# A change to a kernel

A Trainium2 kernel in Tile. Each change is traced through the code before it is run; then its result is given, and at the end why.

## The inputs

From the reference program:

~~~python
D_MODEL = 1024
BATCH = 1
SEQ = 128
DEPTH = 2
DEC_BATCH = 1
DEC_SEQ = 512
PAST_LEN = 128
GRID_W = 64
HEAD_DIM = 64
A_HEADS = 8
A_DK = HEAD_DIM
A_DV = HEAD_DIM
A_W = A_HEADS * A_DV
CONV_K = 5
CHUNK = 64
B_HEADS = 8
B_KV = 2
C_HEADS = 8
C_KV = 2
WINDOW = 128
QBLOCK = 128
D_FF = 4 * D_MODEL
ROPE_THETA = 10000.0
EPS = 1e-6
IN_SIZES = (3 * A_W, A_W, 2 * A_HEADS, 2 * A_HEADS,
            B_HEADS * HEAD_DIM, B_KV * HEAD_DIM, B_KV * HEAD_DIM,
            C_HEADS * HEAD_DIM, C_KV * HEAD_DIM, C_KV * HEAD_DIM, 3 * D_MODEL)
IN_COLS = sum(IN_SIZES)
kernel_name = "hybrid_flow_prefix_gdn_gqa_swa"
~~~

The reference program's inputs, by name, type and shape:

~~~text
x_prompt: float32 [1, 128, 1024]
x_sample: float32 [1, 512, 1024]
cache_k_glob: float32 [1, 2, 128, 2, 64]
cache_v_glob: float32 [1, 2, 128, 2, 64]
cache_k_win: float32 [1, 2, 128, 2, 64]
cache_v_win: float32 [1, 2, 128, 2, 64]
state_delta: float32 [1, 2, 2, 8, 64, 64]
c: float32 [1, 1024]
c_ctx: float32 [1024]
w_mod: float32 [2, 1024, 6144]
b_mod: float32 [2, 6144]
ln1: float32 [2, 1024]
ln2: float32 [2, 1024]
w_in: float32 [2, 1024, 6688]
conv_qkv: float32 [2, 5, 1536]
a_log: float32 [2, 2, 8]
dt_bias: float32 [2, 2, 8]
a_norm: float32 [2, 64]
qk_norm: float32 [2, 4, 64]
sink: float32 [2, 8]
w_br_a: float32 [2, 512, 1024]
w_br_b: float32 [2, 512, 1024]
w_br_c: float32 [2, 512, 1024]
w_o: float32 [2, 1024, 1024]
w_ff1: float32 [2, 1024, 4096]
w_ff2: float32 [2, 4096, 1024]
~~~

## The kernel

This version passes the check below. Parts that the changes do not touch are left out, as marked.

~~~python
from contextlib import ExitStack
import numpy as np
import concourse.bass as bass
import concourse.tile as tile
from concourse import mybir
from concourse._compat import with_exitstack
F32 = mybir.dt.float32
F32R = mybir.dt.float32r
BF16 = mybir.dt.bfloat16
U32 = mybir.dt.uint32
AF = mybir.ActivationFunctionType
ALU = mybir.AluOpType
AX = mybir.AxisListType
P = 128
DM = 1024
NT = 640
NL = 512
HALF = 320
DEPTH = 2
DFF = 4096
KC = 8
EPS = 1e-6
NEG = -1e30
C_ID, C_TRF, C_TRB, C_ONE, C_T64, C_I64, C_SEL, C_QM = 0, 128, 256, 384, 512, 640, 704, 706
C_N = 708
M_GDN, M_BND, M_N = 0, 192, 448
R_ALOG, R_DT, R_QKN, R_SNK = 0, 16, 32, 288
R_N = 296
SLOT = (0, 1, 3, 4, 5)
S_CACHE = 2
A_LN = [2.0 / (2 * i + 1) for i in range(9)]
def bc(ap, axis, n):
    a = ap.unsqueeze(axis)
    shape = list(a.shape)
    shape[axis] = n
    return a.broadcast_to(shape)
def seq(*gens):
    for g in gens:
        yield from g
def pipe(gens, depth):
    gens, active = list(gens), []
    while gens or active:
        while gens and len(active) < depth:
            active.append(gens.pop(0))
        for g in list(active):
            try:
                next(g)
            except StopIteration:
                active.remove(g)
        yield
def weave(*gens):
    active = list(gens)
    while active:
        live = False
        for g in list(active):
            try:
                live |= next(g) is None
            except StopIteration:
                active.remove(g)
        if not live:
            return
@with_exitstack
def kernel_body(ctx: ExitStack, tc: tile.TileContext, d: dict, dbg: dict | None = None):
    nc = tc.nc
    PE, ACT, DVE, POOL = nc.tensor, nc.scalar, nc.vector, nc.gpsimd
    def pool(name, side="left", bufs=1):
        return tc.tile_pool(name=name, bufs=bufs, side=side, reuse_waits="tile")
    cp = ctx.enter_context(tc.tile_pool(name="cp", bufs=1))
    wp = ctx.enter_context(tc.tile_pool(name="wp", bufs=3))
    psum = {}
    def psum_phase(name, **tags):
        if psum:
            psum["stk"].close()
        psum["stk"] = ExitStack()
        psum["pool"] = psum["stk"].enter_context(
            tc.tile_pool(name=name, bufs=1, space=bass.MemoryType.PSUM, reuse_waits="tile"))
        psum["tags"] = tags
    ctx.callback(lambda: psum["stk"].close())
    dp = ctx.enter_context(tc.tile_pool(name="dp", bufs=1, space=bass.MemoryType.DRAM))
    def dump(name, ap):
        if dbg is not None and name in dbg:
            nc.sync.dma_start(out=dbg[name], in_=ap)
    def bank(shape, tag="m", dt=F32):
        return psum["pool"].tile(shape, dt, name=tag, tag=tag, bufs=psum["tags"][tag])
    tt = DVE.tensor_tensor
    stt = DVE.scalar_tensor_tensor
    ts = DVE.tensor_scalar
    ptt = POOL.tensor_tensor
    MUL, ADD, SUB = ALU.mult, ALU.add, ALU.subtract
    cst = cp.tile([P, C_N], F32, name="cst")
    nc.sync.dma_start(out=cst, in_=d["cst"])
    ident = cst[:, C_ID:C_ID + P]
# ... lines 93 to 98 left out
    identb = cp.tile([P, P], BF16, name="identb")
    DVE.tensor_copy(identb, ident)
    mraw = wp.tile([P, M_N], F32, name="wraw", tag="wraw", bufs=3)
    nc.sync.dma_start(out=mraw, in_=d["msk"])
    mskb = cp.tile([P, 3, 64], BF16, name="mskb")
    DVE.tensor_copy(mskb, mraw[:, M_GDN:M_GDN + 192].rearrange("p (d i) -> p d i", d=3))
    bandb = cp.tile([P, 2, P], BF16, name="bandb")
    DVE.tensor_copy(bandb, mraw[:, M_BND:M_BND + 256].rearrange("p (d i) -> p d i", d=2))
    ones1 = cp.tile([P, 1], F32, name="ones1")
    DVE.memset(ones1, 1.0)
    mhalf = cp.tile([P, 16], F32, name="mhalf")
    DVE.memset(mhalf, -0.5)
    def low():
        return tc.high_priority(offset=-4000)
    def split(hi, lo, src, lo_eng=None):
        ACT.copy(hi, src)
        (lo_eng or DVE).tensor_tensor(out=lo, in0=src, in1=hi.bitcast(F32), op=SUB)
    def load_w(src, pl, bufs, lo_eng=None):
        n, c = src.shape[1], src.shape[2]
        raw = wp.tile([P, n, c], F32, name="wraw", tag="wraw", bufs=3)
        wh = pl.tile([P, n, c], F32R, name="wh", tag="wh", bufs=bufs)
        wl = pl.tile([P, n, c], F32R, name="wl", tag="wl", bufs=bufs)
        nc.sync.dma_start(out=raw, in_=src)
        split(wh, wl, raw, lo_eng or POOL)
        return wh, wl
    def mm3(ps, wh, wl, xh, xl, first, last):
        PE.matmul(ps, lhsT=wh, rhs=xh, start=first, stop=False)
        PE.matmul(ps, lhsT=wh, rhs=xl, start=False, stop=False)
        PE.matmul(ps, lhsT=wl, rhs=xh, start=False, stop=last)
    def wcols(w, n, a=0, b=P):
        return [w[0][:, k, a:b] for k in range(n)], [w[1][:, k, a:b] for k in range(n)]
    def gemm_fm(w, xh, xl, half, tag="gm"):
        wh, wl = w
        ps = bank([P, HALF], tag)
        s = slice(half * HALF, half * HALF + HALF)
        n = len(wh)
        for k in range(n):
            mm3(ps, wh[k], wl[k], xh[:, k, s], xl[:, k, s], k == 0, k == n - 1)
        return ps
    def powm(out, in_):
        ptt(out=out, in0=in_, in1=mhalf[:, :in_.shape[1]], op=ALU.pow)
    def tanh_half(out, in_):
        ACT.activation(out, in_, AF.Tanh, scale=0.5)
    cc = cp.tile([P, KC, 2], F32, name="cc")
    nc.sync.dma_start(out=cc, in_=d["cc"])
    cth = cp.tile([P, KC, 2], F32, name="cth")
    tanh_half(cth, cc)
    csil = cp.tile([P, KC, 32], F32, name="csil")
    POOL.memset(csil, 0.0)
    stt(out=cth, in0=cth, scalar=1.0, in1=cc, op0=ADD, op1=MUL)
    ts(out=csil[:, :, 0:2], in0=cth, scalar1=0.5, scalar2=None, op0=MUL)
    lay = []
    for l in range(DEPTH):
        L = {}
        L["mod"] = cp.tile([P, 48, 2], F32, name=f"mod{l}")
        L["A"] = cp.tile([P, 2, KC, 2], F32, name=f"A{l}")
        L["g1h"] = cp.tile([P, KC, 2], F32, name=f"g1h{l}")
        lay.append(L)
    def mod_unit(l, u):
        L = lay[l]
        ps = bank([P, P], "m")
        for k2 in range(4):
            raw = wp.tile([P, 2, 512], F32, name="wraw", tag="wraw", bufs=3)
# ... lines 162 to 166 left out
        sb = wp.tile([P, P], F32, name="modsb", tag="modsb", bufs=2)
        ACT.copy(sb, ps)
        pt = bank([P, 4, 32], "m")
# ... lines 170 to 179 left out
    SEGS = {0: [(0, HALF, 0)], 1: [(HALF, NL, 0), (NL, NT, 1)]}
    GRPS = {0: [(0, 128), (128, 256), (256, 320)], 1: [(320, 384), (384, 512), (512, 640)]}
    def norm(l, n, half, x, hh, hl, npool):
        L = lay[l]
        t0, t1 = half * HALF, half * HALF + HALF
        sh = L["mod"][:, (0 if n == 0 else 24):(8 if n == 0 else 32)]
        acc = npool.tile([P, HALF], F32, name="nacc", tag="nacc", bufs=2)
        for k in range(KC):
            if k == 0:
                ACT.activation(acc, x[:, k, t0:t1], AF.Square)
            else:
                sq = npool.tile([P, HALF], F32, name="nsq", tag="nsq", bufs=2)
# ... lines 192 to 194 left out
        var = npool.tile([P, 3], F32, name="nvar", tag="nvar", bufs=2)
# ... lines 196 to 200 left out
        rstd = npool.tile([P, 3], F32, name="nrstd", tag="nrstd", bufs=2)
        powm(rstd, var)
        pb = bank([P, HALF], "m")
# ... lines 204 to 206 left out
        for k in range(KC):
            tmp = npool.tile([P, HALF], F32, name="ntmp", tag="ntmp", bufs=3)
# ... lines 209 to 214 left out
    x_spill = dp.tile([P, KC, NT], F32, name="x_spill")
    a_spill = dp.tile([4, P, NT], F32, name="a_spill")
    t_spill = dp.tile([6, 5, P, 256], F32, name="t_spill")
    g_spill = dp.tile([24, P, NT], F32, name="g_spill")
    hp_ = ctx.enter_context(tc.tile_pool(name="hp", bufs=1, side="right"))
    xpool = ExitStack()
    xp = xpool.enter_context(pool("xp0", "right"))
    x = xp.tile([P, KC, NT], F32, name="x")
    for half in range(2):
        s = slice(half * HALF, half * HALF + HALF)
        nc.sync.dma_start(out=x[:, :, s], in_=d["xT"][:, :, s])
    def load_params(l, names):
        shapes = {"b_mod": [P, 48], "ln": [P, 2, KC], "rows": [P, R_N], "conv": [P, 12, 5], "an": [P, 1]}
        for n in names:
            lay[l][n] = cp.tile(shapes[n], F32, name=f"{n}{l}", tag=n, bufs=1 if n == "rows" else 2)
            nc.sync.dma_start(out=lay[l][n], in_=d[n][l])
    psum_phase("ps_in", gm=2, m=4)
    for l in range(DEPTH):
        L = lay[l]
# ... lines 234 to 238 left out
        hh = hp_.tile([P, KC, NT], F32R, name="hh", tag="hh")
        hl = hp_.tile([P, KC, NT], F32R, name="hl", tag="hl")
# ... lines 241 to 249 left out
        row = L["rows"]
        def gemm_tm(pieces, t, ps):
            sl = slice(t * P, t * P + P)
            for k in range(KC):
                w = pieces[k // 4]
                PE.matmul(ps, lhsT=hh[:, k, sl], rhs=w[0][:, k % 4], start=(k == 0), stop=False)
                PE.matmul(ps, lhsT=hl[:, k, sl], rhs=w[0][:, k % 4], start=False, stop=False)
                PE.matmul(ps, lhsT=hh[:, k, sl], rhs=w[1][:, k % 4], start=False, stop=(k == KC - 1))
        WB, NG = 3, 8
        FS = (0.1, 0.1, 0.1, 0.1, 0.3)
        PD, QD, NBD, NLB = 2, 2, 2, 5
        GB = dict(cb=1, fraw=2, fgt=1, tm=NLB, gss=2, grs=2, sv=4, Y=2, kgb=2, qeg=2, r2=2, gi=2, gsq=2, kq=2, rm=2, rlb=2, ee=2, wm=5, bb=5, qe=5, op=5)
# ... lines 262 to 264 left out
        def gtile(shape, tag, dt=F32):
            return gp.tile(shape, dt, name=tag, tag=tag, bufs=GB.get(tag, 1))
# ... lines 267 to 290 left out
        def tm_unit(blk):
            pieces = [load_w(d["w_tm"][l, blk, i], gp, WB) for i in range(2)]
            for t in range(5):
                ps = bank([P, 256], "gm")
                with low():
                    gemm_tm(pieces, t, ps)
                raw = gtile([P, 256], "fraw")
                ACT.copy(raw, ps)
                nc.sync.dma_start(out=t_spill[blk, t], in_=raw)
        def gate_unit(j):
            w = wcols(load_w(d["w_fm"][l, 16 + j], gp, WB), KC)
            gt = gtile([P, NT], "fgt")
            for half in range(2):
                s = slice(half * HALF, half * HALF + HALF)
                with low():
                    ps = gemm_fm(w, hh, hl, half)
                tanh_half(gt[:, s], ps)
            nc.sync.dma_start(out=g_spill[j], in_=gt)
# ... lines 309 to 318 left out
        def filler(n):
            while True:
                fill(n / total)
                yield True
        def fill(share):
            credit[0] += share * total
            while units and credit[0] >= units[0][0] - 1e-6:
                n, f, a = units.pop(0)
                credit[0] -= n
                f(*a)
# ... lines 329 to 340 left out
        X = gtile([P, 2, 2, 5, 8], "ee")
        bar = ba.rearrange("p t (a d h) -> p a d t h", a=2, d=2)
        ts(out=X[:, 0], in0=bar[:, 0], scalar1=-1.0, scalar2=None, op0=MUL)
# ... lines 344 to 346 left out
        sa, su, sz, s2 = (gtile([P, 160], n) for n in ("kgb", "qeg", "kq", "gi"))
# ... lines 348 to 351 left out
        ts(out=sa, in0=su, scalar1=2.0, scalar2=None, op0=ADD)
        DVE.reciprocal(out=sa, in_=sa)
        tt(out=sz, in0=su, in1=sa, op=MUL)
        tt(out=s2, in0=sz, in1=sz, op=MUL)
        ts(out=sa, in0=s2, scalar1=A_LN[8], scalar2=None, op0=MUL)
        for i in range(7, 0, -1):
            stt(out=sa, in0=sa, scalar=A_LN[i], in1=s2, op0=ADD, op1=MUL)
        stt(out=sa, in0=sa, scalar=2.0, in1=sz, op0=ADD, op1=MUL)
        stt(out=spf, in0=Xf, scalar=0.0, in1=sa, op0=ALU.max, op1=ADD)
# ... lines 361 to 363 left out
        ts(out=lnb, in0=sp[:, 0], scalar1=-1.0, scalar2=None, op0=MUL)
# ... lines 365 to 381 left out
        ts(out=c3[:, 2], in0=gc[:, 1], scalar1=-1.0, scalar2=None, op0=MUL)
# ... lines 383 to 393 left out
        ts(out=neg, in0=neg, scalar1=-1.0, scalar2=None, op0=MUL)
# ... lines 395 to 399 left out
        def gdn_prep(hp, t, sk, stg, out):
# ... lines 401 to 450 left out
            LB, AB = lbd[ix], abd[ix]
# ... lines 452 to 464 left out
        def gdn_solve(stg, out):
            W = gtile([P, 32, 32], "sv")
            XX = gtile([P, 32, 32], "sv")
# ... lines 468 to 478 left out
            da = gtile([P, 32, 32], "sv")
            db = gtile([P, 32, 32], "sv")
# ... lines 481 to 484 left out
        def gdn_post(hp, t, pr, da, db, res):
# ... lines 486 to 505 left out
            Y = gtile([P, 4, P], "Y")
# ... lines 507 to 527 left out
            def yv(u):
                return Y[:, u, 0:64]
            def yw(u):
                return Y[:, u, 64:128]
# ... lines 532 to 574 left out
        def gdn_scan(hp, post, oh):
            H = gtile([P, 10, 2, 64], "H")
# ... lines 577 to 582 left out
            def step(cf, cb_, of, ob):
                ps = bank([P, 2, 64], "m")
                for h in range(2):
                    for dd, c in ((0, cf), (1, cb_)):
                        s = slice(64 * dd, 64 * dd + 64)
                        PE.matmul(ps[s, h], lhsT=post[c // 2]["wm"][s, c % 2, h], rhs=H[s, c, h],
                                  start=True, stop=True)
                for dd, c, o in ((0, cf, of), (1, cb_, ob)):
                    s = slice(64 * dd, 64 * dd + 64)
                    tt(out=o[s], in0=ps[s], in1=post[c // 2]["bb"][s, c % 2], op=ADD)
# ... lines 593 to 608 left out
        def gdn_out(hp, oh):
# ... lines 610 to 633 left out
            yield
            pb = bank([P, 4, P], "m")
            pb2 = bank([P, P], "m")
            for t in range(5):
                for h in range(2):
                    o = slice(64 * h, 64 * h + 64)
                    PE.matmul(pb[o, t] if t < 4 else pb2[o], lhsT=rv[:, t, h:h + 1].broadcast_to([P, 64]), rhs=ident,
                              start=True, stop=True)
            yield
            tt(out=zz[:, 0:NL], in0=zz[:, 0:NL], in1=pb.rearrange("p t i -> p (t i)"), op=MUL)
            tt(out=zz[:, NL:NT], in0=zz[:, NL:NT], in1=pb2, op=MUL)
            nc.sync.dma_start(out=a_spill[hp], in_=zz)
        lbd = [gtile([P, 2, P], f"lbd{i}") for i in range(NLB)]
        dbd = [gtile([P, 2, P], f"dbd{i}") for i in range(2 * NBD)]
        abd = [gtile([P, 4, P], f"abd{i}") for i in range(NLB)]
        for z in lbd + dbd + abd:
            POOL.memset(z, 0.0)
        def new_stg():
            stg = gtile([P, 32, 32], "sv")
            POOL.memset(stg[:, 20:32], 0.0)
            return stg
        stg, prep, dab = new_stg(), {}, []
        weave(seq(pipe([gdn_prep(0, t, sk, stg, prep) for t in range(5)], PD), gdn_solve(stg, dab)), filler(FS[0]))
        for hp in range(4):
            post, nprep, ndab = {}, {}, []
            oh = gtile([P, NT], "oh")
            a_chain = seq(pipe([gdn_post(hp, t, prep[t], *dab, post) for t in range(5)], QD), gdn_scan(hp, post, oh),
                          gdn_out(hp, oh))
            b_chain = seq()
            if hp < 3:
                sk, stg = gtile([P, 3, 642], "sk"), new_stg()
                b_chain = seq(gdn_feat(hp + 1, sk),
                              pipe([gdn_prep(hp + 1, t, sk, stg, nprep) for t in range(5)], PD),
                              gdn_solve(stg, ndab))
            weave(a_chain, b_chain, filler(FS[hp + 1]))
            prep, dab = nprep, ndab
        fill(1.0)
# ... lines 671 to 673 left out
        ya = yp.tile([P, 4, NT], F32, name="ya", tag="ya")
        nc.sync.dma_start(out=ya, in_=a_spill.rearrange("c p t -> p c t"))
        dump(f"ya{l}", ya)
        bp = ystk.enter_context(pool(f"bp{l}", "right"))
        psum_phase(f"ps_at{l}", gm=2, s2=1, m=4)
        at_ = ExitStack()
        ap = at_.enter_context(pool(f"at{l}", "left"))
        def atile(shape, tag, bufs=1, dt=F32):
            return ap.tile(shape, dt, name=tag, tag=tag, bufs=bufs)
        def qk_norm(raw, nh, t, TA, TB, wrow):
            sq = atile([P, nh, 64], "aq")
            ACT.activation(sq, raw, AF.Square)
            ss = atile([P, nh], "as", 2)
            DVE.tensor_reduce(out=ss, in_=sq, axis=AX.X, op=ADD)
            POOL.tensor_scalar(out=ss, in0=ss, scalar1=1.0 / 64, scalar2=EPS, op0=MUL, op1=ADD)
            rs = atile([P, nh], "ar", 2)
            powm(rs, ss)
            t1 = atile([P, nh, 64], "at1", 2)
            if t < 4:
                t2 = atile([P, nh, 64], "at2")
                tt(out=t1, in0=raw, in1=bc(TA[:, t], 1, nh), op=MUL)
                for e in range(2):
                    ptt(out=t2[:, :, 32 * e:32 * e + 32], in0=raw[:, :, 32 - 32 * e:64 - 32 * e],
                        in1=bc(TB[:, t, 32 * e:32 * e + 32], 1, nh), op=MUL)
                ptt(out=t1, in0=t1, in1=t2, op=ADD)
            else:
                tt(out=t1, in0=raw, in1=bc(wrow, 1, nh), op=MUL)
            tt(out=t1, in0=t1, in1=bc(rs, 2, 64), op=MUL)
            return t1
        def k_store(kf, slot, KT):
            st = atile([P, 2, 2, 2, 64], "kst", 1, F32R)
            ACT.copy(st[:, :, 0], bc(kf, 2, 2))
            tt(out=st[:, :, 1], in0=bc(kf, 2, 2), in1=st[:, :, 0].bitcast(F32), op=SUB)
            pt = bank([P, 4, P], "m")
            sv = st.bitcast(F32).rearrange("p k a r e -> p (k a) (r e)")
            for i in range(4):
                PE.transpose(pt[:, i], sv[:, i], ident)
            ACT.copy(KT[:, :, :, slot * P:slot * P + P], pt.rearrange("p (k a) j -> p k a j", k=2))
        def v_store(vf, slot, VT):
            ACT.copy(VT[:, slot, :, 64:128], vf)
            tt(out=VT[:, slot, :, 0:64], in0=vf, in1=VT[:, slot, :, 64:128].bitcast(F32), op=SUB)
        rope = atile([P, 2, 4, 64], "rope")
        nc.sync.dma_start(out=rope.rearrange("p a t e -> p (a t e)"), in_=d["rope"])
        cosT, sinT = rope[:, 0], rope[:, 1]
        def attention(m, yt):
            qn = row[:, R_QKN:R_QKN + 256].rearrange("p (n e) -> p n e", n=4)
            tabs = []
            for i in range(2):
                TA = atile([P, 4, 64], f"TA{i}")
                TB = atile([P, 4, 64], f"TB{i}")
                w = qn[:, 2 * m + i]
                ptt(out=TA, in0=cosT, in1=bc(w, 1, 4), op=MUL)
                for e in range(2):
                    ptt(out=TB[:, :, 32 * e:32 * e + 32], in0=sinT[:, :, 32 * e:32 * e + 32],
                        in1=bc(w[:, 32 - 32 * e:64 - 32 * e], 1, 4), op=MUL)
                tabs.append((TA, TB, w))
            if m == 1:
                nsink = atile([P, 8], "nsink")
                ts(out=nsink, in0=row[:, R_SNK:R_SNK + 8], scalar1=-1.0, scalar2=None, op0=MUL)
            KT = atile([P, 2, 2, 768], "KT", 1, F32R)
            VT = atile([P, 6, 2, P], "VT", 1, F32R)
            okv = (d["o_kg"], d["o_vg"]) if m == 0 else (d["o_kw"], d["o_vw"])
            ckv = ("ck", "cv") if m == 0 else ("wk", "wv")
            kc_ = atile([P, 2, 64], "kc")
            vc_ = atile([P, 2, 64], "vc")
            nc.sync.dma_start(out=kc_, in_=d[ckv[0]][l])
            nc.sync.dma_start(out=vc_, in_=d[ckv[1]][l])
            k_store(kc_, S_CACHE, KT)
            v_store(vc_, S_CACHE, VT)
            for t in range(5):
                raw = atile([P, 4, 64], "raw", 3)
                nc.sync.dma_start(out=raw.rearrange("p h e -> p (h e)"), in_=t_spill[m * 3, t])
                kf = qk_norm(raw[:, 0:2], 2, t, *tabs[1])
                k_store(kf, SLOT[t], KT)
                v_store(raw[:, 2:4], SLOT[t], VT)
                if t == 4:
                    nc.sync.dma_start(out=okv[0][l], in_=kf)
                    nc.sync.dma_start(out=okv[1][l], in_=raw[:, 2:4])
            for kv in range(2):
                QT = atile([P, 5, 4, P], "QT", 1, F32R)
                for t in range(5):
                    raw = atile([P, 4, 64], "raw", 3)
                    nc.sync.dma_start(out=raw.rearrange("p h e -> p (h e)"), in_=t_spill[m * 3 + 1 + kv, t])
                    qf = qk_norm(raw, 4, t, *tabs[0])
                    st = atile([P, 4, 2, 64], "kst", 1, F32R)
                    split(st[:, :, 0], st[:, :, 1], qf)
                    pt = bank([P, 4, P], "m")
                    sv = st.bitcast(F32).rearrange("p h a e -> p h (a e)")
                    for i in range(4):
                        PE.transpose(pt[:, i], sv[:, i], ident)
                    DVE.tensor_copy(QT[:, t], pt)
                for t in range(5):
                    for hq in range(2):
                        attend(m, kv, t, hq, QT, KT, VT, yt, nsink if m == 1 else None)
        def attend(m, kv, t, hq, QT, KT, VT, yt, nsink):
            if t == 4:
                slots, mk = [5], []
            elif m == 0:
                slots, mk = [0, 1, 2, 3, 4], []
            else:
                slots = [[0, 1, 2], [0, 1, 2, 3], [1, 2, 3, 4], [2, 3, 4]][t]
                mk = [[(1, 1)], [(0, 0), (3, 1)], [(1, 0), (4, 1)], [(3, 0)]][t]
            n = len(slots) * P
            k0 = slots[0] * P
            g0 = kv * 4 + hq * 2
            nb = atile([P, 2], "nb", 2)
            den = atile([P, 2], "den", 2)
            pr = []
            for h in range(2):
                ps = bank([P, 2, 512], "s2")
                if n > 512:
                    pv = ps[:, :, 0:HALF]
                    parts = [(ps[:, i, 0:HALF], k0 + i * HALF, HALF) for i in range(2)]
                else:
                    pv = ps[:, 0, 0:n]
                    parts = [(pv, k0, n)]
                for o, a, w in parts:
                    PE.matmul(o, lhsT=QT[:, t, hq * 2 + h], rhs=KT[:, kv, 0, a:a + w], start=True, stop=False)
                    PE.matmul(o, lhsT=QT[:, t, hq * 2 + h], rhs=KT[:, kv, 1, a:a + w], start=False, stop=not mk)
                for i, (sl, bi) in enumerate(mk):
                    c = (sl - slots[0]) * P
                    PE.matmul(pv[:, c:c + P], lhsT=identb, rhs=bandb[:, bi], start=False, stop=(i == len(mk) - 1))
                mx = atile([P, 1], "mx", 3)
                DVE.tensor_reduce(out=mx, in_=pv, axis=AX.XY if n > 512 else AX.X, op=ALU.max)
                if m == 0:
                    ts(out=nb[:, h:h + 1], in0=mx, scalar1=-0.125, scalar2=None, op0=MUL)
                else:
                    ts(out=nb[:, h:h + 1], in0=mx, scalar1=-0.125, scalar2=nsink[:, g0 + h:g0 + h + 1], op0=MUL,
                       op1=ALU.min)
                p = atile([P, NT], "p", 4)
                pw = p[:, 0:n].rearrange("p (a b) -> p a b", a=2) if n > 512 else p[:, 0:n]
                ACT.activation(pw, pv, AF.Exp, bias=nb[:, h:h + 1], scale=0.125, accum_out=den[:, h:h + 1])
                pr.append(p)
            if m == 1:
                es = atile([P, 2], "es", 2)
                tt(out=es, in0=nb, in1=row[:, R_SNK + g0:R_SNK + g0 + 2], op=ADD)
                ACT.activation(es, es, AF.Exp)
                tt(out=den, in0=den, in1=es, op=ADD)
            rd = atile([P, 2], "rd", 2)
            DVE.reciprocal(out=rd, in_=den)
            for h in range(2):
                POOL.tensor_scalar(out=pr[h][:, 0:n], in0=pr[h][:, 0:n], scalar1=rd[:, h:h + 1], scalar2=1.0,
                                   op0=MUL, op1=MUL)
            po = bank([P, 2, P], "m")
            pof = po.rearrange("p h q -> p (h q)")
            for i, sl in enumerate(slots):
                pt = bank([P, 2, P], "m")
                for h in range(2):
                    PE.transpose(pt[:, h], pr[h][:, i * P:i * P + P], ident)
                ph = atile([P, 256], "ph", 2, F32R)
                pl = atile([P, 256], "pl", 2, F32R)
                split(ph, pl, pt.rearrange("p h q -> p (h q)"))
                PE.matmul(pof, lhsT=VT[:, sl, kv], rhs=ph, start=(i == 0), stop=False)
                PE.matmul(pof, lhsT=VT[:, sl, kv], rhs=pl, start=False, stop=(i == len(slots) - 1))
            tq = atile([P, P], "tq")
            ACT.copy(tq[0:64], po[64:128, 0])
            ACT.copy(tq[64:128], po[0:64, 1])
            for b in range(2):
                s = slice(64 * b, 64 * b + 64)
                tt(out=yt[s, 2 * kv + hq, t * P:t * P + P], in0=po[s, b], in1=tq[s], op=ADD)
        yh = bp.tile([P, 4, NT], F32R, name="yh", tag="yh")
        yl = bp.tile([P, 4, NT], F32R, name="yl", tag="yl")
        mg = bp.tile([P, KC, NT], F32, name="mg", tag="mg")
        def ysplit(yt):
            for c in range(4):
                split(yh[:, c], yl[:, c], yt[:, c])
        def branch(bi, first):
            for j2 in range(4):
                wb = load_w(d["w_br"][l, bi, j2], ap, 2)
                for jj in range(2):
                    j = j2 * 2 + jj
                    jg = bi * 8 + j
                    if jg < NG:
                        gts = bp.tile([P, NT], F32, name="gts", tag="gts", bufs=3)
                        nc.sync.dma_start(out=gts, in_=g_spill[jg])
                    else:
                        wg = wcols(load_w(d["w_fm"][l, 16 + jg], ap, 2), KC)
                    wbj = wcols(wb, 4, jj * P, jj * P + P)
                    for half in range(2):
                        s = slice(half * HALF, half * HALF + HALF)
                        if jg < NG:
                            gt = gts[:, s]
                        else:
                            pg = gemm_fm(wg, hh, hl, half)
                            gt = bp.tile([P, HALF], F32, name="gt", tag="gt", bufs=2)
                            tanh_half(gt, pg)
                        pb = gemm_fm(wbj, yh, yl, half)
                        if first:
                            stt(out=mg[:, j, s], in0=gt, scalar=1.0, in1=pb, op0=ADD, op1=MUL)
                        else:
                            stt(out=gt, in0=gt, scalar=1.0, in1=pb, op0=ADD, op1=MUL)
                            ptt(out=mg[:, j, s], in0=mg[:, j, s], in1=gt, op=ADD)
        yb = bp.tile([P, 4, NT], F32, name="yb", tag="yb")
        ysplit(ya)
        attention(0, yb)
        yc = yp.tile([P, 4, NT], F32, name="yc", tag="ya")
        attention(1, yc)
        branch(0, True)
        ysplit(yb)
        branch(1, False)
        ysplit(yc)
        branch(2, False)
        at_.close()
        dump(f"yb{l}", yb)
        dump(f"yc{l}", yc)
        mh = hp_.tile([P, KC, NT], F32R, name="mh", tag="hh")
        ml = hp_.tile([P, KC, NT], F32R, name="ml", tag="hl")
        for half in range(2):
            s = slice(half * HALF, half * HALF + HALF)
            for j in range(KC):
                split(mh[:, j, s], ml[:, j, s], mg[:, j, s])
        dump(f"mg{l}", mg)
        ystk.close()
        xpool = ExitStack()
        xp = xpool.enter_context(pool(f"xp{l + 1}", "right"))
        x = xp.tile([P, KC, NT], F32, name="x")
        for j in range(KC):
            nc.sync.dma_start(out=x[:, j], in_=d["xT"][:, j] if l == 0 else x_spill[:, j])
        def resid(j, half, ps, gate):
            t0 = half * HALF
            for a, b, c in SEGS[half]:
                stt(out=x[:, j, a:b], in0=ps[:, a - t0:b - t0], scalar=gate[:, j, c:c + 1], in1=x[:, j, a:b],
                    op0=MUL, op1=ADD)
        psum_phase(f"ps_wo{l}", gm=4, m=4)
        with pool(f"wo{l}", "left") as wop:
            ws = [wcols(load_w(d["w_o"][l, j], wop, KC), KC) for j in range(KC)]
            for half in range(2):
                for j in range(KC):
                    resid(j, half, gemm_fm(ws[j], mh, ml, half), L["g1h"])
        dump(f"x1{l}", x)
        h2h = hp_.tile([P, KC, NT], F32R, name="h2h", tag="hh")
        h2l = hp_.tile([P, KC, NT], F32R, name="h2l", tag="hl")
        with pool(f"n2p{l}", "left") as npool:
            for half in range(2):
                norm(l, 1, half, x, h2h, h2l, npool)
        g2 = L["mod"][:, 40:48]
        with pool(f"ff{l}", "left") as fp:
            def ff1(gi_):
                rh = fp.tile([P, 4, NT], F32R, name="rh", tag="rh", bufs=2)
                rl = fp.tile([P, 4, NT], F32R, name="rl", tag="rl", bufs=2)
                for c in range(4):
                    w = wcols(load_w(d["w_ff1"][l, gi_ * 4 + c], fp, 5, DVE), KC)
                    for half in range(2):
                        s = slice(half * HALF, half * HALF + HALF)
                        ps = gemm_fm(w, h2h, h2l, half)
                        r = fp.tile([P, HALF], F32, name="fr", tag="fr", bufs=2)
                        ACT.activation(r, ps, AF.Relu)
                        r2 = fp.tile([P, HALF], F32, name="fr2", tag="fr2", bufs=2)
                        stt(out=r2, in0=ps, scalar=0.0, in1=r, op0=ALU.max, op1=MUL)
                        split(rh[:, c, s], rl[:, c, s], r2, POOL)
                return rh, rl
            def ff2(gi_, r, last):
                ws = []
                for j2 in range(4):
# ... lines 928 to 945 left out
    for half in range(2):
# ... lines 947 to 949 left out
def _consts():
# ... lines 951 to 973 left out
    b = np.concatenate([-sn, sn], -1).reshape(4, P, 64).transpose(1, 0, 2)
    rope = np.concatenate([a.reshape(P, 256), b.reshape(P, 256)], 1)
    m = np.zeros((P, M_N), np.float32)
    m[:, 0:64] = np.where(i >= j, 0, NEG)
# ... lines 978 to 980 left out
    m[:, M_BND + P:M_BND + 2 * P] = np.where(p[None, :] <= p[:, None], 0, NEG)
    return c, m, np.ascontiguousarray(rope)
def _pack(w):
    a = np.ascontiguousarray
    w = {k: np.asarray(v) for k, v in w.items()}
    o = {}
    o["cst"], o["msk"], o["rope"] = _consts()
    xs = np.concatenate([w["x_sample"][0], w["x_prompt"][0]], 0)
    o["xT"] = a(xs.T.reshape(KC, P, NT).transpose(1, 0, 2))
    o["cc"] = a(np.stack([w["c"][0], w["c_ctx"]], -1).reshape(KC, P, 2).transpose(1, 0, 2))
    o["w_mod"] = a(w["w_mod"].reshape(DEPTH, KC, P, 12, 512).transpose(0, 2, 3, 1, 4))
    o["b_mod"] = a(w["b_mod"].reshape(DEPTH, 48, P).transpose(0, 2, 1))
    o["ln"] = a(np.stack([w["ln1"], w["ln2"]], 1).reshape(DEPTH, 2, KC, P).transpose(0, 3, 1, 2))
    rows = np.concatenate([w["a_log"].reshape(DEPTH, 16), w["dt_bias"].reshape(DEPTH, 16),
                           w["qk_norm"].reshape(DEPTH, 256), w["sink"]], 1)
    o["rows"] = a(np.broadcast_to(rows[:, None, :], (DEPTH, P, R_N)))
    o["conv"] = a(w["conv_qkv"].reshape(DEPTH, 5, 12, P).transpose(0, 3, 2, 1))
    o["an"] = a(np.concatenate([w["a_norm"], w["a_norm"]], 1)[:, :, None])
    o["state"] = a(w["state_delta"][0].transpose(0, 1, 3, 2, 4).reshape(DEPTH, P, 8, 64))
    for n, s in (("ck", "cache_k_glob"), ("cv", "cache_v_glob"), ("wk", "cache_k_win"), ("wv", "cache_v_win")):
        o[n] = a(w[s][0])
    wi = w["w_in"]
    def fm(cols):
        return cols.reshape(DEPTH, KC, P, -1, P).transpose(0, 3, 2, 1, 4)
    q, k, v = fm(wi[:, :, 0:512]), fm(wi[:, :, 512:1024]), fm(wi[:, :, 1024:1536])
    qkv = np.stack([k, q, v], 2).reshape(DEPTH, 12, P, KC, P)
    o["w_fm"] = a(np.concatenate([qkv, fm(wi[:, :, 1536:2048]), fm(wi[:, :, 3616:6688])], 1))
    def tm(cols):
        n = cols.shape[-1]
        return cols.reshape(DEPTH, 2, 4, P, n).transpose(0, 1, 3, 2, 4)
    o["w_ba"] = a(wi[:, :, 2048:2080].reshape(DEPTH, KC, P, 32).transpose(0, 2, 1, 3))
    blocks = [wi[:, :, 2592:2848], wi[:, :, 2080:2336], wi[:, :, 2336:2592],
              wi[:, :, 3360:3616], wi[:, :, 2848:3104], wi[:, :, 3104:3360]]
    o["w_tm"] = a(np.stack([tm(b) for b in blocks], 1))
    def kc(x, g, kk, c):
        return x.reshape(DEPTH, g, kk, P, -1, c).transpose(0, 1, 4, 3, 2, 5)
    o["w_br"] = a(np.concatenate([kc(w[n], 1, 4, 256) for n in ("w_br_a", "w_br_b", "w_br_c")], 1))
    o["w_o"] = a(fm(w["w_o"]))
    o["w_ff1"] = a(fm(w["w_ff1"]))
    o["w_ff2"] = a(kc(w["w_ff2"], 8, 4, 256))
    return o
_OUTS = {"yT": (P, KC, NT), "o_kg": (DEPTH, P, 2, 64), "o_vg": (DEPTH, P, 2, 64), "o_kw": (DEPTH, P, 2, 64),
         "o_vw": (DEPTH, P, 2, 64), "o_state": (DEPTH, P, 8, 64)}
def kernel(**inputs):
    import concourse.bacc as _bacc
    import concourse.tile as _tile
    from concourse import mybir as _mybir
    from concourse.bass_utils import run_bass_kernel_spmd as _run
    arrays = _pack(inputs)
    nc = _bacc.Bacc("TRN2", target_bir_lowering=False, num_devices=1)
    d = {n: nc.dram_tensor(n, a.shape, _mybir.dt.from_np(a.dtype), kind="ExternalInput").ap()
         for n, a in arrays.items()}
    for n, s in _OUTS.items():
        d[n] = nc.dram_tensor(n, s, F32, kind="ExternalOutput").ap()
    with _tile.TileContext(nc) as tc:
        kernel_body(tc, d)
    r = _run(nc, [arrays], core_ids=[0]).results[0]
    y = r["yT"].transpose(2, 1, 0).reshape(NT, DM)
    st = r["o_state"].reshape(DEPTH, 2, 64, 8, 64).transpose(0, 1, 3, 2, 4)[None]
    return (y[NL:][None].copy(), y[:NL][None].copy(), r["o_kg"][None], r["o_vg"][None], r["o_kw"][None],
            r["o_vw"][None], np.ascontiguousarray(st))
~~~

## The check

Each version is built for the chip and then run in the instruction-level simulator with its race detector on. The run must end, and the outputs must be finite and agree with the reference within bounds. A version can fail by a data race, a semaphore race, a deadlock, NaN or inf, wrong values, a read of memory that it has not written, or a refusal by the build. The simulator fills memory that was never written with NaN and refuses most reads of bytes that still belong to an earlier tile. Tile gives a tile its slot at its first write; tiles of one tag take their slots in the order in which the code first writes them, while other ready work may be reordered; a deadlock over slots is found when the kernel is built.

## Change 1, to the kernel above

~~~diff
--- before.py
+++ after.py
@@ -675,22 +675,23 @@
         nc.sync.dma_start(out=ya, in_=a_spill.rearrange("c p t -> p c t"))
         dump(f"ya{l}", ya)
         bp = ystk.enter_context(pool(f"bp{l}", "right"))
-        psum_phase(f"ps_at{l}", gm=2, s2=1, m=4)
+        psum_phase(f"ps_at{l}", gm=1, s2=2, pt=2, po=1)
         at_ = ExitStack()
         ap = at_.enter_context(pool(f"at{l}", "left"))
         def atile(shape, tag, bufs=1, dt=F32):
             return ap.tile(shape, dt, name=tag, tag=tag, bufs=bufs)
-        def qk_norm(raw, nh, t, TA, TB, wrow):
-            sq = atile([P, nh, 64], "aq")
+        def qk_norm(raw, nh, t, res, TA, TB, wrow):
+            sq = atile([P, nh, 64], "aq", 2)
             ACT.activation(sq, raw, AF.Square)
             ss = atile([P, nh], "as", 2)
             DVE.tensor_reduce(out=ss, in_=sq, axis=AX.X, op=ADD)
             POOL.tensor_scalar(out=ss, in0=ss, scalar1=1.0 / 64, scalar2=EPS, op0=MUL, op1=ADD)
             rs = atile([P, nh], "ar", 2)
             powm(rs, ss)
+            yield
             t1 = atile([P, nh, 64], "at1", 2)
             if t < 4:
-                t2 = atile([P, nh, 64], "at2")
+                t2 = atile([P, nh, 64], "aq", 2)
                 tt(out=t1, in0=raw, in1=bc(TA[:, t], 1, nh), op=MUL)
                 for e in range(2):
                     ptt(out=t2[:, :, 32 * e:32 * e + 32], in0=raw[:, :, 32 - 32 * e:64 - 32 * e],
@@ -698,13 +699,14 @@
                 ptt(out=t1, in0=t1, in1=t2, op=ADD)
             else:
                 tt(out=t1, in0=raw, in1=bc(wrow, 1, nh), op=MUL)
+            yield
             tt(out=t1, in0=t1, in1=bc(rs, 2, 64), op=MUL)
-            return t1
+            res.append(t1)
         def k_store(kf, slot, KT):
             st = atile([P, 2, 2, 2, 64], "kst", 1, F32R)
             ACT.copy(st[:, :, 0], bc(kf, 2, 2))
             tt(out=st[:, :, 1], in0=bc(kf, 2, 2), in1=st[:, :, 0].bitcast(F32), op=SUB)
-            pt = bank([P, 4, P], "m")
+            pt = bank([P, 4, P], "pt")
             sv = st.bitcast(F32).rearrange("p k a r e -> p (k a) (r e)")
             for i in range(4):
                 PE.transpose(pt[:, i], sv[:, i], ident)
@@ -715,9 +717,11 @@
         rope = atile([P, 2, 4, 64], "rope")
         nc.sync.dma_start(out=rope.rearrange("p a t e -> p (a t e)"), in_=d["rope"])
         cosT, sinT = rope[:, 0], rope[:, 1]
-        def attention(m, yt):
+        nsink = atile([P, 8], "nsink")
+        ts(out=nsink, in0=row[:, R_SNK:R_SNK + 8], scalar1=-1.0, scalar2=None, op0=MUL)
+        def kv_start(m, A):
             qn = row[:, R_QKN:R_QKN + 256].rearrange("p (n e) -> p n e", n=4)
-            tabs = []
+            A["tabs"] = []
             for i in range(2):
                 TA = atile([P, 4, 64], f"TA{i}")
                 TB = atile([P, 4, 64], f"TB{i}")
@@ -726,46 +730,50 @@
                 for e in range(2):
                     ptt(out=TB[:, :, 32 * e:32 * e + 32], in0=sinT[:, :, 32 * e:32 * e + 32],
                         in1=bc(w[:, 32 - 32 * e:64 - 32 * e], 1, 4), op=MUL)
-                tabs.append((TA, TB, w))
-            if m == 1:
-                nsink = atile([P, 8], "nsink")
-                ts(out=nsink, in0=row[:, R_SNK:R_SNK + 8], scalar1=-1.0, scalar2=None, op0=MUL)
-            KT = atile([P, 2, 2, 768], "KT", 1, F32R)
-            VT = atile([P, 6, 2, P], "VT", 1, F32R)
-            okv = (d["o_kg"], d["o_vg"]) if m == 0 else (d["o_kw"], d["o_vw"])
+                A["tabs"].append((TA, TB, w))
+            A["KT"] = atile([P, 2, 2, 768], "KT", 1, F32R)
+            A["VT"] = atile([P, 6, 2, P], "VT", 1, F32R)
+            A["QT"] = {}
             ckv = ("ck", "cv") if m == 0 else ("wk", "wv")
             kc_ = atile([P, 2, 64], "kc")
             vc_ = atile([P, 2, 64], "vc")
             nc.sync.dma_start(out=kc_, in_=d[ckv[0]][l])
             nc.sync.dma_start(out=vc_, in_=d[ckv[1]][l])
-            k_store(kc_, S_CACHE, KT)
-            v_store(vc_, S_CACHE, VT)
-            for t in range(5):
-                raw = atile([P, 4, 64], "raw", 3)
-                nc.sync.dma_start(out=raw.rearrange("p h e -> p (h e)"), in_=t_spill[m * 3, t])
-                kf = qk_norm(raw[:, 0:2], 2, t, *tabs[1])
-                k_store(kf, SLOT[t], KT)
-                v_store(raw[:, 2:4], SLOT[t], VT)
-                if t == 4:
-                    nc.sync.dma_start(out=okv[0][l], in_=kf)
-                    nc.sync.dma_start(out=okv[1][l], in_=raw[:, 2:4])
-            for kv in range(2):
-                QT = atile([P, 5, 4, P], "QT", 1, F32R)
-                for t in range(5):
-                    raw = atile([P, 4, 64], "raw", 3)
-                    nc.sync.dma_start(out=raw.rearrange("p h e -> p (h e)"), in_=t_spill[m * 3 + 1 + kv, t])
-                    qf = qk_norm(raw, 4, t, *tabs[0])
-                    st = atile([P, 4, 2, 64], "kst", 1, F32R)
-                    split(st[:, :, 0], st[:, :, 1], qf)
-                    pt = bank([P, 4, P], "m")
-                    sv = st.bitcast(F32).rearrange("p h a e -> p h (a e)")
-                    for i in range(4):
-                        PE.transpose(pt[:, i], sv[:, i], ident)
-                    DVE.tensor_copy(QT[:, t], pt)
-                for t in range(5):
-                    for hq in range(2):
-                        attend(m, kv, t, hq, QT, KT, VT, yt, nsink if m == 1 else None)
-        def attend(m, kv, t, hq, QT, KT, VT, yt, nsink):
+            k_store(kc_, S_CACHE, A["KT"])
+            v_store(vc_, S_CACHE, A["VT"])
+            yield
+        def kv_prep(m, t, A):
+            okv = (d["o_kg"], d["o_vg"]) if m == 0 else (d["o_kw"], d["o_vw"])
+            raw = atile([P, 4, 64], "raw", 2)
+            nc.sync.dma_start(out=raw.rearrange("p h e -> p (h e)"), in_=t_spill[m * 3, t])
+            res = []
+            yield from qk_norm(raw[:, 0:2], 2, t, res, *A["tabs"][1])
+            if t == 4:
+                nc.sync.dma_start(out=okv[0][l], in_=res[0])
+                nc.sync.dma_start(out=okv[1][l], in_=raw[:, 2:4])
+            v_store(raw[:, 2:4], SLOT[t], A["VT"])
+            yield
+            k_store(res[0], SLOT[t], A["KT"])
+            yield
+        def q_prep(m, kv, t, A):
+            raw = atile([P, 4, 64], "raw", 2)
+            nc.sync.dma_start(out=raw.rearrange("p h e -> p (h e)"), in_=t_spill[m * 3 + 1 + kv, t])
+            res = []
+            yield from qk_norm(raw, 4, t, res, *A["tabs"][0])
+            yield
+            st = atile([P, 4, 2, 64], "kst", 1, F32R)
+            split(st[:, :, 0], st[:, :, 1], res[0])
+            yield
+            pt = bank([P, 4, P], "pt")
+            sv = st.bitcast(F32).rearrange("p h a e -> p h (a e)")
+            for i in range(4):
+                PE.transpose(pt[:, i], sv[:, i], ident)
+            QT = atile([P, 4, P], "QT", 3, F32R)
+            DVE.tensor_copy(QT, pt)
+            A["QT"][kv, t] = QT
+            yield
+        def att_front(m, kv, t, hq, A, S):
+            QT, KT = A["QT"][kv, t], A["KT"]
             if t == 4:
                 slots, mk = [5], []
             elif m == 0:
@@ -778,7 +786,7 @@
             g0 = kv * 4 + hq * 2
             nb = atile([P, 2], "nb", 2)
             den = atile([P, 2], "den", 2)
-            pr = []
+            pvs, pr = [], []
             for h in range(2):
                 ps = bank([P, 2, 512], "s2")
                 if n > 512:
@@ -788,11 +796,15 @@
                     pv = ps[:, 0, 0:n]
                     parts = [(pv, k0, n)]
                 for o, a, w in parts:
-                    PE.matmul(o, lhsT=QT[:, t, hq * 2 + h], rhs=KT[:, kv, 0, a:a + w], start=True, stop=False)
-                    PE.matmul(o, lhsT=QT[:, t, hq * 2 + h], rhs=KT[:, kv, 1, a:a + w], start=False, stop=not mk)
+                    PE.matmul(o, lhsT=QT[:, hq * 2 + h], rhs=KT[:, kv, 0, a:a + w], start=True, stop=False)
+                    PE.matmul(o, lhsT=QT[:, hq * 2 + h], rhs=KT[:, kv, 1, a:a + w], start=False, stop=not mk)
                 for i, (sl, bi) in enumerate(mk):
                     c = (sl - slots[0]) * P
                     PE.matmul(pv[:, c:c + P], lhsT=identb, rhs=bandb[:, bi], start=False, stop=(i == len(mk) - 1))
+                pvs.append(pv)
+            yield
+            for h in range(2):
+                pv = pvs[h]
                 mx = atile([P, 1], "mx", 3)
                 DVE.tensor_reduce(out=mx, in_=pv, axis=AX.XY if n > 512 else AX.X, op=ALU.max)
                 if m == 0:
@@ -804,6 +816,7 @@
                 pw = p[:, 0:n].rearrange("p (a b) -> p a b", a=2) if n > 512 else p[:, 0:n]
                 ACT.activation(pw, pv, AF.Exp, bias=nb[:, h:h + 1], scale=0.125, accum_out=den[:, h:h + 1])
                 pr.append(p)
+                yield
             if m == 1:
                 es = atile([P, 2], "es", 2)
                 tt(out=es, in0=nb, in1=row[:, R_SNK + g0:R_SNK + g0 + 2], op=ADD)
@@ -814,65 +827,127 @@
             for h in range(2):
                 POOL.tensor_scalar(out=pr[h][:, 0:n], in0=pr[h][:, 0:n], scalar1=rd[:, h:h + 1], scalar2=1.0,
                                    op0=MUL, op1=MUL)
-            po = bank([P, 2, P], "m")
+            S.update(pr=pr, slots=slots, args=(m, kv, t, hq))
+            yield
+        def att_back(A, S, yt):
+            pr, slots = S["pr"], S["slots"]
+            m, kv, t, hq = S["args"]
+            VT, n = A["VT"], len(slots)
+            def load(i):
+                c = min(2, n - i)
+                pt = bank([P, 2, 2, P], "pt")
+                for a in range(c):
+                    for h in range(2):
+                        PE.transpose(pt[:, a, h], pr[h][:, (i + a) * P:(i + a + 1) * P], ident)
+                ph = atile([P, 2, 256], "ph", 2, F32R)
+                pl = atile([P, 2, 256], "pl", 2, F32R)
+                split(ph[:, 0:c], pl[:, 0:c], pt[:, 0:c].rearrange("p a h q -> p a (h q)"))
+                return ph, pl, c
+            nxt = load(0)
+            yield
+            po = bank([P, 2, P], "po")
             pof = po.rearrange("p h q -> p (h q)")
-            for i, sl in enumerate(slots):
-                pt = bank([P, 2, P], "m")
-                for h in range(2):
-                    PE.transpose(pt[:, h], pr[h][:, i * P:i * P + P], ident)
-                ph = atile([P, 256], "ph", 2, F32R)
-                pl = atile([P, 256], "pl", 2, F32R)
-                split(ph, pl, pt.rearrange("p h q -> p (h q)"))
-                PE.matmul(pof, lhsT=VT[:, sl, kv], rhs=ph, start=(i == 0), stop=False)
-                PE.matmul(pof, lhsT=VT[:, sl, kv], rhs=pl, start=False, stop=(i == len(slots) - 1))
+            for i in range(0, n, 2):
+                ph, pl, c = nxt
+                if i + 2 < n:
+                    nxt = load(i + 2)
+                for a in range(c):
+                    w = VT[:, slots[i + a], kv]
+                    PE.matmul(pof, lhsT=w, rhs=ph[:, a], start=(i + a == 0), stop=False)
+                    PE.matmul(pof, lhsT=w, rhs=pl[:, a], start=False, stop=(i + a == n - 1))
+                yield
             tq = atile([P, P], "tq")
             ACT.copy(tq[0:64], po[64:128, 0])
             ACT.copy(tq[64:128], po[0:64, 1])
             for b in range(2):
                 s = slice(64 * b, 64 * b + 64)
                 tt(out=yt[s, 2 * kv + hq, t * P:t * P + P], in0=po[s, b], in1=tq[s], op=ADD)
+            yield
         yh = bp.tile([P, 4, NT], F32R, name="yh", tag="yh")
         yl = bp.tile([P, 4, NT], F32R, name="yl", tag="yl")
         mg = bp.tile([P, KC, NT], F32, name="mg", tag="mg")
         def ysplit(yt):
             for c in range(4):
                 split(yh[:, c], yl[:, c], yt[:, c])
-        def branch(bi, first):
-            for j2 in range(4):
-                wb = load_w(d["w_br"][l, bi, j2], ap, 2)
-                for jj in range(2):
-                    j = j2 * 2 + jj
-                    jg = bi * 8 + j
+        def branch(bi):
+            for j in range(8):
+                jg = bi * 8 + j
+                if jg < NG:
+                    gts = bp.tile([P, NT], F32, name="gts", tag="gts", bufs=2)
+                    nc.sync.dma_start(out=gts, in_=g_spill[jg])
+                else:
+                    wg = wcols(load_w(d["w_fm"][l, 16 + jg], ap, 2), KC)
+                raw = wp.tile([P, 4, P], F32, name="wraw", tag="wraw", bufs=3)
+                bh = atile([P, 4, P], "bh", 2, F32R)
+                bl = atile([P, 4, P], "bl", 2, F32R)
+                nc.sync.dma_start(out=raw, in_=d["w_br"][l, bi, j])
+                split(bh, bl, raw, POOL)
+                wbj = wcols((bh, bl), 4)
+                for half in range(2):
+                    s = slice(half * HALF, half * HALF + HALF)
                     if jg < NG:
-                        gts = bp.tile([P, NT], F32, name="gts", tag="gts", bufs=3)
-                        nc.sync.dma_start(out=gts, in_=g_spill[jg])
+                        gt = gts[:, s]
                     else:
-                        wg = wcols(load_w(d["w_fm"][l, 16 + jg], ap, 2), KC)
-                    wbj = wcols(wb, 4, jj * P, jj * P + P)
-                    for half in range(2):
-                        s = slice(half * HALF, half * HALF + HALF)
-                        if jg < NG:
-                            gt = gts[:, s]
-                        else:
+                        with low():
                             pg = gemm_fm(wg, hh, hl, half)
-                            gt = bp.tile([P, HALF], F32, name="gt", tag="gt", bufs=2)
-                            tanh_half(gt, pg)
+                        gt = bp.tile([P, HALF], F32, name="gt", tag="gt", bufs=2)
+                        tanh_half(gt, pg)
+                        yield 2
+                    with low():
                         pb = gemm_fm(wbj, yh, yl, half)
-                        if first:
-                            stt(out=mg[:, j, s], in0=gt, scalar=1.0, in1=pb, op0=ADD, op1=MUL)
-                        else:
-                            stt(out=gt, in0=gt, scalar=1.0, in1=pb, op0=ADD, op1=MUL)
-                            ptt(out=mg[:, j, s], in0=mg[:, j, s], in1=gt, op=ADD)
+                    if bi == 0:
+                        stt(out=mg[:, j, s], in0=gt, scalar=1.0, in1=pb, op0=ADD, op1=MUL)
+                    else:
+                        stt(out=gt, in0=gt, scalar=1.0, in1=pb, op0=ADD, op1=MUL)
+                        ptt(out=mg[:, j, s], in0=mg[:, j, s], in1=gt, op=ADD)
+                    yield 1
         yb = bp.tile([P, 4, NT], F32, name="yb", tag="yb")
         ysplit(ya)
-        attention(0, yb)
         yc = yp.tile([P, 4, NT], F32, name="yc", tag="ya")
-        attention(1, yc)
-        branch(0, True)
-        ysplit(yb)
-        branch(1, False)
+        ready = [False]
+        def proj():
+            yield from branch(0)
+            while not ready[0]:
+                yield 0
+            ysplit(yb)
+            yield from branch(1)
+        work = proj()
+        acc = [0.0]
+        def afill(n):
+            while True:
+                acc[0] = min(acc[0] + n, 4.0)
+                while acc[0] > 0:
+                    k = next(work, 0)
+                    if k == 0:
+                        break
+                    acc[0] -= k
+                yield True
+        AF_ = (0.3, 0.3, 0.3)
+        As, last = [{}, {}], None
+        for m, yt in ((0, yb), (1, yc)):
+            A = As[m]
+            order = [(kv, t) for kv in range(2) for t in range(5)]
+            chain = seq(kv_start(m, A), pipe([kv_prep(m, t, A) for t in range(5)], 2),
+                        *[q_prep(m, kv, t, A) for kv, t in order[:2]])
+            weave(last if last is not None else seq(), chain, afill(AF_[0]))
+            ready[0], last = m == 1, None
+            for i, (kv, t) in enumerate(order):
+                for hq in range(2):
+                    S = {}
+                    gens = [att_front(m, kv, t, hq, A, S)]
+                    if last is not None:
+                        gens.insert(0, last)
+                    if hq == 0 and i + 2 < len(order):
+                        gens.append(q_prep(m, *order[i + 2], A))
+                    weave(*gens, afill(AF_[1 + m]))
+                    last = att_back(A, S, yt)
+        weave(last, afill(AF_[2]))
+        psum_phase(f"ps_br{l}", gm=4)
+        for _ in work:
+            pass
         ysplit(yc)
-        branch(2, False)
+        for _ in branch(2):
+            pass
         at_.close()
         dump(f"yb{l}", yb)
         dump(f"yc{l}", yc)
@@ -1014,7 +1089,7 @@
     o["w_tm"] = a(np.stack([tm(b) for b in blocks], 1))
     def kc(x, g, kk, c):
         return x.reshape(DEPTH, g, kk, P, -1, c).transpose(0, 1, 4, 3, 2, 5)
-    o["w_br"] = a(np.concatenate([kc(w[n], 1, 4, 256) for n in ("w_br_a", "w_br_b", "w_br_c")], 1))
+    o["w_br"] = a(np.concatenate([kc(w[n], 1, 4, 128) for n in ("w_br_a", "w_br_b", "w_br_c")], 1))
     o["w_o"] = a(fm(w["w_o"]))
     o["w_ff1"] = a(fm(w["w_ff1"]))
     o["w_ff2"] = a(kc(w["w_ff2"], 8, 4, 256))
~~~

### Trace

1. The hunks in order.
 - PSUM phase: `gm=2, s2=1, m=4` becomes `gm=1, s2=2, pt=2, po=1`.
 - `qk_norm` is a generator. `aq` has 2 buffers, and `t2` moves from `at2` to `aq`.
 - `k_store` uses bank `pt`. `nsink` is made once, ahead of both branches.
 - `attention` splits into `kv_start`, `kv_prep` and `q_prep`. `raw` goes from 3 to 2 buffers, and `QT` from one [P,5,4,P] to three [P,4,P].
 - `attend` splits into `att_front` and `att_back`. `ph` and `pl` widen to [P,2,256].
 - `branch` is a generator. `gts` goes from 3 to 2, `bh` and `bl` are new, and `w_br` comes in 128-column pieces.
 - A driver weaves these, then `psum_phase(f"ps_br{l}", gm=4)` follows.
 - `_pack`: `kc(w[n], 1, 4, 128)`.

2. PSUM banks. An `s2` tile [P,2,512] fp32 is 4 KiB, two banks, so two tiles take 4. `gm` takes 1, `pt` ([P,2,2,P] = 512 fp32) 2, `po` 1. The sum is 8 of 8, which fits. No printed line of this phase asks for tag `m`: `k_store` and `q_prep` say `"pt"`, and `att_back` says `"pt"` and `"po"`. `ps_br` needs 4 banks.

3. Weight layout. `kc` reshapes to (2,1,4,128,8,128) and transposes to (2,1,8,128,4,128); three of them concatenated on axis 1 give (2,3,8,128,4,128). `d["w_br"][l, bi, j]` is [128,4,128], which matches `raw`. `wcols((bh, bl), 4)` takes columns 0 to 128. Index and shape agree.

4. Driver loops. `weave` stops when no generator yields None. `afill` yields True, so it never keeps a weave alive. `acc` grows by 0.3 and `next(work, 0)` subtracts 1 or 2; a 0 breaks out both while `ready` is False and after exhaustion. `ready[0], last = m == 1, None` sets False after m=0's preparation and True after m=1's, by when the last `att_back` of m=0 has run. `ysplit(yb)` therefore comes after every write of `yb`, and after all of `branch(0)` by `yield from`.

5. Does `QT` with 3 buffers stall? Trip i=0 has (0,0) and (0,1) made and prepares (0,2) during hq=0: three live. At i=1, (0,0) has had both its fronts, and (0,3) takes its slot. At i=9 nothing is prepared. `att_back` does not read `QT`. For m=1 the two initial tiles find only finished readers.

6. Probability tiles: each front makes two `p` tiles and the preceding back reads two more, which is 4 of 4. The back is placed first by `gens.insert(0, last)`, and it finishes inside that weave. `nb`, `den` and `rd` stay within one front. The two `pt` tiles are each emptied by the `split` right after the transposes.

7. Does `VT`, one buffer, deadlock between m=0 and m=1? In the weave the last back emits `load(0)`, then `kv_start(1)` emits `v_store` into the new `VT`, and only then does the back emit its matmul on the old `VT`. The new write waits for a release that depends on that matmul. The matmul needs `ph`, `pl` and `po`, none of which depends on the new `VT`, and ready work may be reordered ahead of the waiting copy. No cycle appears. The closing fact is that the operands come from `load(0)`, emitted earlier.

8. `raw`, `at1` and `aq` in the depth-2 pipe: generator 0 and generator 1 each hold one `raw` and one `t1`. `sq` is read by the reduce before the first yield, so `t2` takes a slot whose readers precede it. `kst` is filled and transposed in one step by `k_store`; in `q_prep` its transposes come one yield later, and only `att_back`, `att_front` and the filler interleave there, none writing `kst`.

9. Accumulation. In `att_back`, `start` is true only at i+a=0 and `stop` only at n-1, on its own bank. For n=5 the loads hold 2, 2 and 1 slots, so each slot is used once. Values agree with the earlier loop.

10. SBUF growth. Added: `bh`, `bl` 4 × 2048 = 8192 and `ph`, `pl` +4096. Removed: `QT` 10240 − 6144 = 4096, `raw` 1024, `gts` 2560. `aq` +1024 cancels `at2`. Net +4608 bytes per partition. Does this still fit? The phase holds `cp`, `wp`, `hp`, `yp`, `bp` and `at` together.

11. Sum in bytes, padded to 32.
 - `cp`: cst 2848, identb 256, mskb 384, bandb 512, ones1 32, mhalf 64, cc and cth 128, csil 1024, mod 768, A 256, g1h 128, b_mod 384, ln 128, rows 1184, conv 512, an 64: 8672.
 - `wp`: wraw 12288, modsb 1024: 13312.
 - `hp`: hh and hl 40960. `yp`: 10240.
 - `bp`: yh, yl 20480, mg 20480, yb 10240, gts 5120, gt 2560: 58880.
 - `at`: aq 2048, as and ar 128, at1 2048, kst 2048, rope 2048, TA/TB 4096, nsink 32, KT 12288, VT 6144, kc/vc 1024, raw 2048, QT 6144, nb/den/mx/es/rd 352, p 10240, ph/pl 8192, tq 512, wh/wl 16384, bh/bl 8192: 83968.
 Total 216032.

12. The Trainium skill's SBUF page gives 224 KiB active less 16 KiB of descriptor scratch, about 208 KiB, 212992 bytes. The new total is 3040 over. The old kernel by the same count is 216032 − 4608 = 211424, which is 1568 under, so the count agrees with a passing base. `yp` and `gp` are opened or closed in lines left out; the count assumes only `ya` in `yp` and nothing left of `gp` or `x`. Anything more would only raise it. Can a printed tile drop out? `wh`/`wl` are still used by `branch(1)` and `branch(2)` in `ap`, `bh`/`bl` by every branch, and all of `at` stays open until `at_.close()` after `branch(2)`. None drops.

13. Weighing. Dataflow, PSUM and slot order close; the riskiest there is the new `VT` ahead of the old one's last matmul, closed in step 7. What does not close is space: the pools live at once exceed the usable partition by about 3 KiB, on every schedule, before anything runs. The uncertainty is the exact reserve, given only as approximate. The forecast is a refusal by the build for lack of SBUF.

Verdict before the run: the build refuses it (chance of passing: 36 in 100).

### Result

The version was refused by the build.

~~~text
ValueError: Not enough space for pool "at0" with 82 kb per partition, max_allocated=0 in MemoryType.SB. There was 78.875 kb per partition left
  Pool allocated at kernel.py:680
  line 1111, in kernel: kernel_body(tc, d)
~~~

## Trying a fix

Steps 11 and 12 found this: `at0` asks 82 kb, the 83968 bytes counted there, against 78.875 kb (80768) left, so 3200 bytes must go. One buffer each for the new `bh` and `bl` frees 4096 and leaves the attention pipeline's buffers alone.

~~~diff
--- before.py
+++ after.py
@@ -879,6 +879,6 @@
                     wg = wcols(load_w(d["w_fm"][l, 16 + jg], ap, 2), KC)
                 raw = wp.tile([P, 4, P], F32, name="wraw", tag="wraw", bufs=3)
-                bh = atile([P, 4, P], "bh", 2, F32R)
-                bl = atile([P, 4, P], "bl", 2, F32R)
+                bh = atile([P, 4, P], "bh", 1, F32R)
+                bl = atile([P, 4, P], "bl", 1, F32R)
                 nc.sync.dma_start(out=raw, in_=d["w_br"][l, bi, j])
                 split(bh, bl, raw, POOL)
~~~

`at0` falls to 79872 bytes, 896 below what was left, and later pools do not grow. In `branch`, both halves' matmuls on one `bh`/`bl` pair are emitted before the next `split` writes its successor, so the single slot closes no cycle. The remaining risk is a second fault hidden by the refusal, chiefly the new `VT` written before the old one's last matmul in program order; the slot wait appears satisfiable there. Chance of passing: 77 in 100.

The patched version passed the check.

The run confirms that the version with single `bh` and `bl` buffers builds and passes; it was not run on a chip. The patch cures the fault and keeps the change's generators. It gives up an overlap: the next piece's `split` waits for the current piece's last matmul. Giving the pair the tags `wh` and `wl`, whose slots are large enough, is another place; no run tested it.

## Why change 1 failed

The deciding rule is the message's: a pool must fit what the open pools leave in a partition. The Trainium skill's SBUF page, with roughly 208 KiB usable, agrees with it. Before change 1, `at0` was 7168 bytes smaller, while the third `gts` in `bp` took 2560 more, so 1408 bytes were to spare by the message's figures.

On a chip. The build refuses this version, so no program exists and nothing reaches a chip.

The trace in hindsight. Steps 10 to 12 decided it, and the `at` sum in step 11 holds exactly. Step 12 is false at "3040 over", which the message makes 3200, and its "1568 under" should be 1408 for the same reason. The printed tiles outside `at` come to 132064, while 208 KiB less the space left is 132224. The missing 160 bytes are in no tile that step 11 counts. Step 12's assumption that only `ya` sits in `yp` and that `gp` is closed rested on left-out lines, and the message fits it. The result settles the doubt over the reserve. The doubt of step 7 about `VT` could not be tested in the refused version; the patched version keeps that order and ran through in the simulator.

To carry over. When a change widens buffers or adds tags in a pool opened while others stay open, add all open pools in padded bytes against the usable partition, and look for tags, such as `bh` and `bl` here, that can do with one buffer because every reader of a tile is emitted before the next tile's first write.
